# A change to a kernel

A Trainium2 kernel in raw Bass. Each change is traced through the code before it is run; then its result is given, and at the end why.

## The inputs

From the reference program:

~~~python
D_MODEL = 1024
BATCH = 1
SEQ = 4096
DEPTH = 1
N_MEM = 256
D_MIX = D_MODEL
D_GLA = D_MIX // 2
GLA_HEADS = 4
GLA_DK = (D_GLA // 2) // GLA_HEADS
GLA_DV = D_GLA // GLA_HEADS
GLA_RANK = 16
GLA_NORMALIZER = 16.0
CHUNK = 64
D_POOL = D_MIX // 4
POOL_WINDOWS = (2, 4, 8, 16)
POOL_GROUP = D_POOL // len(POOL_WINDOWS)
D_MEM = D_MIX - D_GLA - D_POOL
MEM_HEADS = 4
MEM_DH = D_MEM // MEM_HEADS
EPS = 1e-6
SPLIT_SIZES = (
    GLA_HEADS * GLA_DK,
    GLA_HEADS * GLA_DK,
    D_GLA,
    GLA_RANK,
    D_GLA,
    D_POOL,
    D_POOL,
    D_MEM,
    D_MEM,
)
D_IN = int(sum(SPLIT_SIZES))
SPLIT_IDX = [int(i) for i in np.cumsum(SPLIT_SIZES)[:-1]]
kernel_name = "hybrid_gla_pool_memxattn_block"
_drawn_inputs = setup_inputs
def setup_inputs(seed: int = 0) -> dict:
    key = jax.random.key(seed)
    ks = jax.random.split(key, 14)
    f = jnp.float32
    return {
        "x": jax.random.normal(ks[0], (BATCH, SEQ, D_MODEL), f),
        "mem": jax.random.normal(ks[1], (BATCH, N_MEM, D_MODEL), f),
        "norm_g": 1.0 + 0.02 * jax.random.normal(ks[2], (D_MODEL,), f),
        "w_in": jax.random.normal(ks[3], (D_MODEL, D_IN), f) * D_MODEL ** -0.5,
        "w_gk_up": jax.random.normal(ks[4], (GLA_RANK, GLA_HEADS * GLA_DK), f) * GLA_RANK ** -0.5,
        "b_gk": 0.01 * jax.random.normal(ks[5], (GLA_HEADS * GLA_DK,), f),
        "gla_norm_g": 1.0 + 0.02 * jax.random.normal(ks[6], (GLA_DV,), f),
        "pool_w": jax.random.normal(ks[7], (len(POOL_WINDOWS), POOL_GROUP, POOL_GROUP), f) * POOL_GROUP ** -0.5,
        "pool_scale": 1.0 + 0.02 * jax.random.normal(ks[8], (D_POOL,), f),
        "mem_norm_g": 1.0 + 0.02 * jax.random.normal(ks[9], (D_MODEL,), f),
        "w_mem_kv": jax.random.normal(ks[10], (D_MODEL, 2 * D_MEM), f) * D_MODEL ** -0.5,
        "w_out": jax.random.normal(ks[11], (D_MIX, D_MODEL), f) * D_MIX ** -0.5,
        "final_g": 1.0 + 0.02 * jax.random.normal(ks[12], (D_MODEL,), f),
    }
def setup_inputs(seed=0):
    import zlib
    import numpy as np
    out = dict(_drawn_inputs(seed))
    spreads = {}
    factors = {'norm_g': 3.26,
     'b_gk': 52.401,
     'gla_norm_g': 194.51,
     'pool_scale': 110.64,
     'mem_norm_g': 63.144,
     'final_g': 24.219}
    for name, (base, spread) in spreads.items():
        noise = np.random.default_rng([zlib.crc32(name.encode()), seed]).standard_normal(out[name].shape)
        drawn = base * np.exp(spread * noise) if base else spread * noise
        out[name] = __import__('jax').numpy.asarray(drawn.astype(out[name].dtype))
    for name, factor in factors.items():
        out[name] = (out[name] * factor).astype(out[name].dtype)
    return out
~~~

## The kernel

This version passes the check below. Parts that the changes do not touch are left out, as marked.

~~~python
from contextlib import ExitStack
import numpy as np
import concourse.bass as bass
from concourse import mybir
ALU = mybir.AluOpType
ACT = mybir.ActivationFunctionType
AX = mybir.AxisListType
F32 = mybir.dt.float32
F16 = mybir.dt.float16
I32 = mybir.dt.int32
BF16 = mybir.dt.bfloat16
P = 128
D = 1024
KT = D // P
TB = 256
NT = TB // P
CHUNK = 64
NC = TB // CHUNK
HEADS = 4
DK = 64
DV = 128
RANK = 16
NPAIR = HEADS // 2
NMEM = 256
MT = NMEM // P
# ... lines 26 to 41 left out
O_X, O_XS, O_MIX, O_T, O_U, O_QB = 0, 8192, 24576, 32768, 41216, 43392
O_KD, O_KE, O_V, O_GATE, O_MHL = 47488, 49536, 51584, 55680, 63872
O_KAB, O_ST, O_S, O_Y, O_QM, O_SG, O_TP, O_END = 72064, 76160, 80256, 85376, 89472, 91520, 95616, 103808
QK, GV, UM, GG, PM = range(5)
NPROD = 7
# ... lines 47 to 62 left out
STAGES = 3
# ... lines 64 to 86 left out
def hybrid_block(nc, xt, x, memt, w_qk, w_v, w_qm, w_g, w_p, w_ut, w_gk_up, vecs, pool_w, counts, w_mem, w_out,
                 final_g, out):
    NB = xt.shape[0]
    ctx = ExitStack()
    with ctx:
        def sb(name, shape, dt):
            return ctx.enter_context(nc.sbuf_tensor(name, shape, dt))
        def sem(name):
            return ctx.enter_context(nc.semaphore(name))
        wres = sb("wres", [P, 2 * NPROD, 2 * 4 * 256], F16)
        wv = sb("wv", [P, 2, KT, 512], F16)
        ring = sb("ring", [P, SLOTS, 2 * 4 * 256], F16)
        wlr = sb("wlr", [P, KT, 2 * RANK], F16)
        arena = sb("arena", [P, O_END // 4], F32)
        ident = sb("ident", [P, P], F32)
        ident16 = sb("ident16", [P, P], F16)
# ... lines 103 to 106 left out
        kst = sb("kst", [P, NPAIR, 2, 2, NMEM], F16)
        vm = sb("vm", [P, 2, MT, 256], F16)
# ... lines 109 to 113 left out
        dec = sb("dec", [P, NPAIR, NC], F32)
# ... lines 115 to 125 left out
        def view(off, shape, dt):
            size = int(np.prod(shape)) * (2 if dt in (F16, BF16) else 4)
# ... lines 128 to 137 left out
        gg_d = nc.dram_tensor("gate_parts", (P, NPROD + 1, 2048), F16).ap()
        pm_d = nc.dram_tensor("side_parts", (P, NPROD + 1, 2048), F16).ap()
        fold_d = nc.dram_tensor("fold_parts", (P, KT, 256), F32).ap()
        wo_d = nc.dram_tensor("out_parts", (P, 2, 4, 2, 2, 512), F16).ap()
        xb = view(O_X, [KT, TB], F32)
        xs = view(O_XS, [2, 2, 4, 512], F16)
# ... lines 144 to 155 left out
        phl = [view(O_T + 4096 + 2048 * b, [2, 2, NMEM], F16) for b in range(2)]
        ub = view(O_U, [2, HALO + TB], F32)
        qb = view(O_QB, [NPAIR, 2, TB], F32)
        kd = view(O_KD, [NPAIR, TB], F32)
        ke = view(O_KE, [NPAIR, TB], F32)
# ... lines 161 to 163 left out
        mhl = view(O_MHL, [2, KT, TB], F16)
        pt = view(O_XS + 8192, [NPAIR, 8, TB], F16)
        ket = view(O_KAB, [NT, HEADS, DK], F32)
        sT = view(O_ST, [NT, 2 * NPAIR, P], F32)
        S = view(O_S, [NC + 1, NPAIR, P], F32)
        yb = view(O_Y, [D], F32)
        qst = view(O_QM, [NPAIR, 2, TB], F16)
# ... lines 171 to 180 left out
        rg16 = [wres[:, 8:10, :].rearrange("p s c -> p (s c)"), view(O_TP, [4096], F16)]
# ... lines 182 to 197 left out
        spare = [view(o, [2048], F16) for o in (O_SG, O_KAB, O_V)]
        wot = [ap.rearrange("p (h r c) -> p h r c", h=2, r=2)
               for ap in (spare[1], spare[2], spare[0], fg[:, :].bitcast(F16))]
# ... lines 201 to 237 left out
            return xb[:, 4 * k:4 * k + 4, t * P:(t + 1) * P]
        def x_part(r, b):
            return xs[:, b // 4, r, b % 4, :].rearrange("p (k t) -> p k t", k=4)
        def cut(ap, t):
            return ap[:, :, t * P:(t + 1) * P]
# ... lines 243 to 249 stand in the diff
        def region3(g, name):
            return region(g, name).rearrange("p (j t) -> p j t", j=2)
        def col(n):
            return sca[:, n:n + 1]
        sw, iw, sc_in = sca[:, 0:5], sca[:, 8:13], sca[:, 16:21]
# ... lines 255 to 265 left out
        c_out = {QK: (qtmp, kd), UM: (ub[:, :, HALO:], qtmp), GG: (gate[:, 0:2, :], gate[:, 2:4, :]),
                 PM: (gate[:, 4:6, :], gate[:, 6:8, :])}
        d_vec, d_late, d_up, d_mem, d_wut, d_x, d_res, d_store = (
            sem(n) for n in ("d_vec", "d_late", "d_up", "d_mem", "d_wut", "d_x", "d_res", "d_store"))
        d_slot = [sem(f"d_slot{s}") for s in range(SLOTS)]
# ... lines 271 to 276 stand in the diff
            sem(n) for n in ("built", "ident_ok", "zeroed", "kept", "mem_sq", "mem_sum", "mem_ms", "mem_rs",
                             "mem_n"))
        mem_kv, fold_done, fold_out = (sem(n) for n in ("mem_kv", "fold_done", "fold_out"))
        max_in, w_sq, w_tot, tops, o_sq2 = (sem(n) for n in ("max_in", "w_sq", "w_tot", "tops", "o_sq2"))
        g_ready, w_scaled, kv_scaled, o_scaled = (sem(n) for n in ("g_ready", "w_scaled", "kv_scaled", "o_scaled"))
        hi_vk, lo_vk, hi_o, lo_o, hi_wv, lo_wv, hi_lr, lo_lr = (
            sem(n) for n in ("hi_vk", "lo_vk", "hi_o", "lo_o", "hi_wv", "lo_wv", "hi_lr", "lo_lr"))
        hi_c, lo_c, cb_ok = (sem(n) for n in ("hi_c", "lo_c", "cb_ok"))
        pe_f = {QK: sem("pe_qk"), UM: sem("pe_um"), GG: sem("pe_gg"), PM: sem("pe_pm")}
        cp = {QK: sem("cp_qk"), UM: sem("cp_um"), GG: sem("cp_gg"), PM: sem("cp_pm")}
        ad = {QK: sem("ad_qk"), UM: sem("ad_um"), GG: sem("ad_gg"), PM: sem("ad_pm")}
# ... lines 288 to 294 stand in the diff
            sem(n) for n in ("ket_out", "p_exp", "p_hi", "rb_st", "x_hi", "o_sq", "o_st", "m_hi"))
# ... lines 296 to 303 stand in the diff
        m_st, sc_ok, cut_ok = (sem(n) for n in ("m_st", "sc_ok", "cut_ok"))
        d_tail = [sem(f"d_tail{t}") for t in range(NT)]
        half_max, y_gain, y_end = (sem(n) for n in ("half_max", "y_gain", "y_end"))
        block = ctx.enter_context(nc.Block())
        def run_blocks(eng, step, tail):
            step(0, True, False, False)
            step(1, False, True, False)
            step(2, False, False, False)
            step(3, False, False, False)
            with eng.Fori(WHOLE, NB - 1) as i:
                step(i, False, False, False)
            step(NB - 1, False, False, True)
            tail(NB)
# ... lines 317 to 331 left out
        def _(sp):
# ... lines 333 to 344 left out
            def gates_in(chunks):
                for c in chunks:
                    to_slot(GG_SLOT[c], gg_d[:, c, :])
            def sides_in(chunks):
                for c in chunks:
                    to_slot(PM_SLOT[c], pm_d[:, c, :])
# ... lines 351 to 358 stand in the diff
                for c in cs:
                    to_slot(WHOLE_SLOT[g][c], dram[:, KEPT[g][c], :])
            def tile_in(k):
                if k >= STAGES:
                    sp.wait_ge(o_sq2, k - STAGES + 1)
                sp.dma_start(stage[k % STAGES], w_out[:, k, :]).then_inc(d_tile[k % STAGES], 16)
            def tile_again(k):
                n = AGAIN_STAGE[k % 4]
                if k >= 4:
                    sp.wait_ge(lo_o, k - 3)
                elif n == STAGES:
                    sp.wait_ge(pe_pv, 1)
# ... lines 371 to 376 stand in the diff
            def made_out(n):
                g, c = MADE[n]
                sp.wait_ge(lo_c, COMBINED + n + 1)
                dram = (gg_d if g == GG else pm_d)[:, c, :].rearrange("p (r k c) -> p r k c", r=2, k=4)
                for r in range(2):
                    sp.dma_start(dram[:, r, :, :], place[n][:, r, :, :]).then_inc(d_new if n else d_new0, 16)
# ... lines 383 to 398 left out
            def step(i, first, second, last):
                if not last:
# ... lines 401 to 404 left out
                else:
                    sp.wait_ge(x_lo, x_base(NB))
                    for t in range(NT):
                        sp.dma_start(yt[t], x[(NB - 1) * TB + t * P:(NB - 1) * TB + (t + 1) * P, :]).then_inc(d_tail[t], 16)
                if first:
                    sp.wait_ge(fold_out, 4)
                    sp.dma_start(fold_d, rum[:, :, 0:256]).then_inc(d_fold, 16)
                    sp.wait_ge(lo_wv, 2)
                    sp.wait_ge(lo_c, LATER[QK] + 4)
                    sp.wait_ge(lo_lr, 1)
                    for n in range(STAGES):
                        tile_in(n)
# ... lines 417 to 428 stand in the diff
                if is_whole(i):
                    if second:
                        for k in range(KT):
                            if k < 4:
                                tile_again(k + 4)
# ... lines 434 to 444 left out
                    sp.wait_ge(pe_f[GG], 3 * i + 3)
                    out_in(((0, 1), (0, 2), (0, 3), (1, 1)))
                    sp.wait_ge(pe_f[PM], 3 * i + 3)
# ... lines 448 to 452 left out
                else:
                    sp.wait_ge(pe_f[GG], 3 * i + 1)
                    sides_in((1, 2, 3))
                    sp.wait_ge(pe_f[GG], 3 * i + 2)
                    sides_in((4, 5, 6))
                    residual(i - 1, 0)
                    sp.wait_ge(pe_f[GG], 3 * i + 3)
                    out_in(((1, 0),))
                    sp.wait_ge(pe_f[PM], 3 * i + 1)
                    out_in(((0, 0), (0, 1), (0, 2)))
                    sp.wait_ge(pe_f[PM], 3 * i + 2)
# ... lines 464 to 469 stand in the diff
                    sp.wait_ge(pe_out, 4 * i - 1)
                    whole_in(GG, gg_d, (0, 1, 2))
                    whole_in(PM, pm_d, (3,))
                    sp.wait_ge(pe_out, 4 * i)
                    whole_in(GG, gg_d, (3,))
                    whole_in(PM, pm_d, (0, 1, 2))
                elif not last:
# ... lines 477 to 481 left out
                store(i - 1, 1)
            def tail(n):
                r = (n - 1) * TB
                sp.wait_ge(y_end, 1)
                sp.dma_start(out[r:r + P, :], yt[0]).then_inc(d_store, 16)
# ... lines 487 to 493 stand in the diff
                pe.wait_ge(sq_add, 3 * (n + 1))
                nc.tensor.matmul(bank[3][:, 0:TB], ones[:, :], sq[:, 0, :], start=True, stop=True).then_inc(pe_rb, 1)
            def total(g):
                pe.wait_ge(w_sq, 2 * (g + 1))
                nc.tensor.matmul(all_w[g], ones[:, :], w_top[:, 2 * g:2 * g + 1], start=True, stop=False)
# ... lines 499 to 503 left out
            def memory_kv():
                pe.wait_ge(d_mem, 32)
                pe.wait_ge(mem_n, KT)
                for j in range(2):
                    for k in range(KT):
                        mm = nc.tensor.matmul(bank[6][:, j * NMEM:(j + 1) * NMEM], wmraw[:, k, j * P:(j + 1) * P],
                                              memb[:, k, :], start=k == 0, stop=k == KT - 1)
                mm.then_inc(mem_kv, 1)
                pe.wait_ge(lr_out, 1)
                rms_sum(1)
                for j in range(MT):
                    for k in range(KT):
                        mm = nc.tensor.matmul(bank[7][:, j * 256:(j + 1) * 256], memb[:, k, j * P:(j + 1) * P],
                                              wmraw[:, k, 256:512], start=k == 0, stop=k == KT - 1)
                mm.then_inc(mem_kv, 1)
            def fold_pool():
                pe.wait_ge(d_wut, 16)
                pe.wait_ge(d_up, 32)
                for n in range(KT // 2):
                    if n >= 2:
                        pe.wait_ge(fold_out, n - 1)
                    for k in (2 * n, 2 * n + 1):
                        for g in range(2):
                            mm = nc.tensor.matmul(bank[4 + 2 * (n % 2)][:, (k % 2) * 256 + g * P:(k % 2) * 256 + g * P + P],
                                                  wut[:, k, g * P:(g + 1) * P], pwb[:, g, :], start=True, stop=True)
                    mm.then_inc(fold_done, 1)
# ... lines 530 to 534 left out
            def split(ap, tiles, parts):
                last = (tiles - 1, 2)
                for k in range(tiles):
                    for n, (a, b) in enumerate(((0, 0), (0, 1), (1, 0))):
                        lhs, rhs = parts(k, a, b)
                        mm = nc.tensor.matmul(ap, lhs, rhs, start=k == 0 and n == 0, stop=(k, n) == last)
                return mm
            def whole(i, g, row, b):
                for j in range(2):
                    ap = bank[b][:, j * TB:(j + 1) * TB]
                    for k in range(KT):
# ... lines 546 to 551 left out
                        for n, (p, r) in enumerate(((0, 0), (0, 1), (1, 0))):
                            mm = nc.tensor.matmul(ap, whole_parts[g][c][:, p, k % 4, j * P:(j + 1) * P],
                                                  xs[:, 0, r, q:q + 2, (k % 4) * P:(k % 4 + 1) * P],
                                                  start=k == 0 and n == 0, stop=k == KT - 1 and n == 2)
                mm.then_inc(pe_f[g], 1 + row)
            def product(i, g, c, b, name):
# ... lines 558 to 567 left out
                for j in range(2):
                    ap = region(g, name)[:, j * P:(j + 1) * P]
                    for k in range(4):
                        for n, (p, r) in enumerate(((0, 0), (0, 1), (1, 0))):
                            mm = nc.tensor.matmul(ap, w[:, p, k, j * P:(j + 1) * P], x_part(r, b)[:, k, :],
                                                  start=fresh and j == 0 and k == 0 and n == 0, stop=k == 3 and n == 2,
                                                  skip_group_check=True)
                return mm
            def phase(i, g, n):
# ... lines 577 to 581 left out
                for c, b, name in PHASES[n]:
                    mm = product(i, g, c, b, name)
                mm.then_inc(pe_f[g], 1)
# ... lines 585 to 587 left out
            def out_proj(j, n, arrived=None):
                t, h = n // 2, n % 2
                if n == 0:
                    pe.wait_ge(m_hi, j + 1)
                    pe.wait_ge(m_lo, j + 1)
# ... lines 593 to 599 left out
            def mix_sum(n):
                pe.wait_ge(mmax_ok, n + 1)
# ... lines 602 to 606 left out
            def step(i, first, second, last):
# ... lines 608 to 614 left out
                for r in range(2):
                    for half in range(2):
                        for g in range(4):
# ... lines 618 to 620 left out
                            mm = nc.tensor.matmul(bank[3][32 * g:32 * g + 32, 0:TB], wlr[:, k, :], rhs,
                                                  start=r == 0 and half == 0, stop=r == 1 and half == 1)
                mm.then_inc(pe_lr, 1)
# ... lines 624 to 636 left out
                else:
                    pe.wait_ge(mix_g, 2 * i)
                for j in range(2):
                    mm = nc.tensor.matmul(bank[5][:, j * TB:(j + 1) * TB], up4[:, j * P:(j + 1) * P],
                                          lrs[:, :], start=True, stop=True)
                mm.then_inc(pe_logit, 1)
# ... lines 643 to 668 left out
                elif is_whole(i):
# ... lines 670 to 675 left out
                    pe.wait_ge(mix_m, i)
# ... lines 677 to 691 left out
                else:
                    pe.wait_ge(mix_m, i)
# ... lines 694 to 709 left out
                    if not last:
                        rms_sum(i + 1)
                    pe.wait_ge(ad[QK], 4 * (i + 1))
                    values(0).then_inc(pe_v, 1)
                    values(1).then_inc(pe_v, 1)
                pe.wait_ge(ke_ok, i + 1)
                pe.wait_ge(kd_ok, i + 1)
                pe.wait_ge(q_ok, 2 * (i + 1))
# ... lines 718 to 724 stand in the diff
                        n = t * NPAIR + p
                        mm = nc.tensor.transpose(bank[4][:, n * P:(n + 1) * P], ke[:, p, t * P:(t + 1) * P],
                                                 ident[:, :])
                mm.then_inc(pe_ket, 1)
                for t in range(NT):
                    for p in range(NPAIR):
                        n = t * NPAIR + p
                        for odd in range(2):
                            for h in range(2):
                                r = slice(64 * h, 64 * h + 64)
                                c = slice((2 * t + odd) * CHUNK, (2 * t + odd + 1) * CHUNK)
                                mm = nc.tensor.matmul(bank[6 + h][64 * odd:64 * odd + 64, n * CHUNK:(n + 1) * CHUNK],
                                                      kd[r, p, c], qb[r, p, h, c], start=True, stop=True,
                                                      skip_group_check=True)
                mm.then_inc(pe_sc, 1)
                def mem_scores(n):
                    t, p, b = n // NPAIR, n % NPAIR, 2 + n % 2
                    if n == 0:
                        pe.wait_ge(qm_lo, 2 * (i + 1))
                    if n == 1 and not last:
# ... lines 745 to 747 left out
                    for h in range(2):
                        for r in range(2):
                            mm = nc.tensor.matmul(bank[b][:, h * NMEM:(h + 1) * NMEM], qst[:, p, h, t * P:(t + 1) * P],
                                                  kst[:, p, h, r, :], start=r == 0, stop=r == 1)
                    mm.then_inc(pe_ms, 1)
                def states(t):
                    for p in range(NPAIR):
                        for odd in range(2):
                            for e in range(2):
                                rows, h = slice(64 * odd, 64 * odd + 64), 2 * p + e
                                n = t * NPAIR + p
                                mm = nc.tensor.matmul(bank[5 - odd][64 * e:64 * e + 64, n * DV:(n + 1) * DV],
# ... lines 760 to 775 stand in the diff
                            nc.tensor.matmul(bank[b][:, h * TB + t * P:h * TB + (t + 1) * P],
                                             v[:, t, (2 * p + h) * DV:(2 * p + h + 1) * DV],
                                             sT[:, t, 2 * p + h, :], start=t == 0 and h == 0, stop=False,
                                             skip_group_check=True)
                    o3 = bank[b][:, :].rearrange("p (h t) -> p h t", h=2)
                    for c in range(NC):
                        mm = nc.tensor.matmul(o3[:, :, c * CHUNK:(c + 1) * CHUNK], S[:, c, p, :],
                                              qb[:, p, :, c * CHUNK:(c + 1) * CHUNK], start=False,
                                              stop=c == NC - 1, skip_group_check=True)
                    mm.then_inc(pe_o, 1)
                def head_ms(p):
                    pe.wait_ge(o_sq, 2 * i + p + 1)
                    nc.tensor.matmul(bank[6 + p][:, :], ones[:, :], osq[p], start=True,
                                     stop=True).then_inc(pe_msq, 1)
                def quarter(n):
                    if not first:
                        out_proj(i - 1, n, i)
# ... lines 793 to 798 left out
                quarter(0)
# ... lines 800 to 803 left out
                if first:
                    pe.wait_ge(w_scaled, 5)
                states(0)
                states(1).then_inc(pe_st, 1)
                quarter(1)
# ... lines 809 to 831 stand in the diff
                        for n, (a, b) in enumerate(((0, 0), (0, 1), (1, 0))):
# ... lines 833 to 839 stand in the diff
                    head_ms(0)
# ... lines 841 to 847 stand in the diff
                mix_sum(n - 1)
                for q, b in enumerate((4, 5, 2, 3)):
                    t, h = q // 2, q % 2
                    for k in range(KT):
                        if q == 0 and k % 2 == 0:
                            pe.wait_ge(m_hi, n + k // 2)
                            pe.wait_ge(m_lo, n + k // 2)
                        for j, (p, r) in enumerate(((0, 0), (0, 1), (1, 0))):
                            mm = nc.tensor.matmul(bank[b][:, :], mhl[:, p, k, t * P:(t + 1) * P],
                                                  wo[h][k // 2][:, r, k % 2, :], start=k == 0 and j == 0,
                                                  stop=k == KT - 1 and j == 2)
                    mm.then_inc(pe_out, 1)
            for i in range(NB):
                step(i, i == 0, i == 1, i == NB - 1)
            tail(NB)
        @block.scalar
        def _(act):
# ... lines 865 to 869 left out
            def mem_squares():
                act.wait_ge(d_mem, 32)
                act.wait_ge(xn_ok, 2)
# ... lines 873 to 898 left out
            def x_plain(n):
                if not isinstance(n, int) or n:
                    act.wait_ge(pe_v, 2 * n)
                    act.wait_ge(pe_f[PM], 3 * n)
                for k in range(2):
                    act.wait_ge(xn_ok, 2 * n + k + 1)
# ... lines 905 to 907 left out
            def x_mixed(n, b):
                m = X_READY[b] - 2
                if b == SG3:
                    act.wait_ge(pe_pv, n)
                act.wait_ge(sg_ok, 4 * n - 4 * WHOLE + m)
                nc.scalar.activation(x_part(0, b), sg[(m - 1) % 2], ACT.Copy).then_inc(x_hi, 1)
            def weights_hi(g, chunks):
                act.wait_ge(w_scaled, g + 1)
                for c in chunks:
                    nc.scalar.activation(whole_parts[g][c][:, 0, :, :], block_of(g, c // 2, c % 2), ACT.Copy,
                                         scale=sw[:, g:g + 1]).then_inc(hi_c, 1)
            def made_hi(n):
# ... lines 920 to 925 left out
                if c == 6 and n >= 8:
                    act.wait_ge(pe_f[g], 3 * WHOLE)
                nc.scalar.activation(place[n][:, 0, :, :], made_from(n), ACT.Copy, scale=sw[:, g:g + 1]).then_inc(hi_c, 1)
            def first_row(i, g):
                act.wait_ge(pe_f[g], 3 * i + 1)
# ... lines 931 to 936 left out
            def values_hi():
                act.wait_ge(kv_scaled, 1)
                nc.scalar.activation(vm[:, 0, :, :], vraw, ACT.Copy, scale=s_v).then_inc(hi_vk, 1)
# ... lines 940 to 950 left out
            def tile_square(k):
                act.wait_ge(d_tile[k % STAGES], 16 * (k // STAGES + 1))
                if k:
                    act.wait_ge(o_sq2, k)
                nc.scalar.activation(shadow, stage[k % STAGES], ACT.Square, scale=o_gain[:, k:k + 1],
# ... lines 956 to 965 left out
            def early_copies(i, g):
                act.wait_ge(pe_f[g], 3 * i + 1)
                nc.scalar.activation(tp[LANE[g]][0], region3(g, "a"), ACT.Copy, scale=scale[g][0]).then_inc(cp[g], 1)
                nc.scalar.activation(tp[LANE[g]][1], region3(g, "b"), ACT.Copy, scale=scale[g][1]).then_inc(cp[g], 1)
            def second_copy(i, g):
                act.wait_ge(pe_f[g], 3 * i + 2)
                nc.scalar.activation(tp[LANE[g]][2], region3(g, "a"), ACT.Copy, scale=scale[g][0]).then_inc(cp[g], 1)
            def third_copy(i, g):
                act.wait_ge(pe_f[g], 3 * i + 3)
# ... lines 975 to 997 left out
            def step(i, first, second, last):
                act.wait_ge(pe_lr, i + 1)
                if not first:
                    act.wait_ge(mix_g, 2 * i)
# ... lines 1002 to 1009 left out
                elif is_whole(i):
# ... lines 1011 to 1017 left out
                    act.wait_ge(pe_pv, i)
# ... lines 1019 to 1086 left out
                elif is_whole(i):
# ... lines 1088 to 1096 left out
                    act.wait_ge(mix_m, i)
# ... lines 1098 to 1104 left out
                    act.wait_ge(m_lo, i)
# ... lines 1106 to 1110 left out
                    act.wait_ge(mix_p, i)
# ... lines 1112 to 1131 left out
                else:
# ... lines 1133 to 1139 left out
                    if not last:
                        act.wait_ge(m_lo, i)
# ... lines 1142 to 1149 left out
                    if not last:
# ... lines 1151 to 1168 left out
                def p_exp_of(n):
                    act.wait_ge(max_ok, 4 * i + n + 1)
                    nc.scalar.activation(nm[:, 2 * n:2 * n + 2], mx[:, 2 * n:2 * n + 2], ACT.Copy,
                                         scale=sc_neg).then_inc(nmax_ok, 1)
                    act.wait_ge(nmax_ok, 4 * i + n + 1)
                    if n >= 2:
                        act.wait_ge(p_lo, 4 * i + n - 1)
# ... lines 1176 to 1182 stand in the diff
                                                 accum_out=psum_p[:, 2 * n + h:2 * n + h + 1])
                    a.then_inc(p_exp, 1)
# ... lines 1185 to 1191 stand in the diff
                    a.then_inc(p_hi, 1)
                def raw_gate(n):
                    if first:
                        g = GG if n < 2 else PM
                        act.wait_ge(pe_f[g], 1 + 2 * (n % 2))
# ... lines 1197 to 1210 left out
                elif not last:
# ... lines 1212 to 1227 left out
                for p, b in ((0, 5), (1, 4)):
                    act.wait_ge(pe_o, 2 * i + p + 1)
# ... lines 1230 to 1236 left out
                if not last and not is_whole(i + 1):
                    x_mixed(i + 1, SG3)
                    x_mixed(i + 1, SG1)
                for p in range(NPAIR):
                    act.wait_ge(pe_msq, 2 * i + p + 1)
# ... lines 1242 to 1245 left out
                if not last and not is_whole(i + 1):
                    x_mixed(i + 1, SG2)
                    x_mixed(i + 1, SG4)
            def tail(n):
                act.wait_ge(m_st, 4 * n)
                act.wait_ge(pe_out, 4 * (n - 1))
                for k in range(0, KT, 2):
                    nc.scalar.activation(mhl[:, 0, k:k + 2, :], mixed[:, k:k + 2, :], ACT.Copy, scale=s_m).then_inc(m_hi, 1)
                norm_y(n - 2, 1)
                added, norms = 4 * n, 6 * (n - 1)
                act.wait_ge(y_add, added + 2)
                nc.scalar.activation(junk, yt[0], ACT.Square, accum_out=ysum[:, 0:1]).then_inc(y_nm, 1)
                act.wait_ge(y_nm, norms + 1)
                nc.scalar.activation(yr[:, 1:2], ysum[:, 0:1], ACT.Ln, bias=eps[:, 0:1], scale=1.0 / D).then_inc(y_nm, 1)
                act.wait_ge(y_nm, norms + 2)
                nc.scalar.activation(yr[:, 0:1], yr[:, 1:2], ACT.Exp, scale=-0.5).then_inc(y_nm, 1)
                act.wait_ge(y_add, added + 3)
                act.wait_ge(y_nm, norms + 3)
                nc.scalar.activation(junk[:, 0:512], yt[1][:, 0:512], ACT.Square,
                                     accum_out=last_sum[:, 0:1]).then_inc(y_nm, 1)
                act.wait_ge(y_add, added + 4)
                nc.scalar.activation(junk[:, 512:], yt[1][:, 512:], ACT.Square,
                                     accum_out=last_sum[:, 1:2]).then_inc(y_nm, 1)
                act.wait_ge(y_nm, norms + 5)
                act.wait_ge(y_gain, 1)
                nc.scalar.activation(last_root, last_sum[:, 1:2], ACT.Ln, bias=last_bias, scale=1.0 / D).then_inc(y_nm, 1)
                act.wait_ge(y_nm, norms + 6)
                nc.scalar.activation(last_root, last_root, ACT.Exp, scale=-0.5).then_inc(y_nm, 1)
                act.wait_ge(y_nm, norms + 7)
                act.wait_ge(y_gain, 2)
                nc.scalar.activation(yt[1][:, 0:512], yt[1][:, 0:512], ACT.Copy, scale=last_root).then_inc(y_nm, 1)
                act.wait_ge(y_nm, norms + 8)
                r = (n - 1) * TB + P
                act.dma_start(out[r:r + P, 0:512], yt[1][:, 0:512]).then_inc(d_store, 16)
            run_blocks(act, step, tail)
        @block.vector
        def _(dve):
# ... lines 1283 to 1306 left out
            def weights_lo(g, chunks):
                for c in chunks:
# ... lines 1309 to 1317 left out
            def second_row(i, g):
                dve.wait_ge(pe_f[g], 3 * i + 3)
# ... lines 1320 to 1354 left out
            def normalise(n):
                dve.wait_ge(rb_st, 2 * n + 2)
                for k in range(KT):
                    a = nc.vector.scalar_tensor_tensor(xb[:, k, :], xb[:, k, :], gx[:, k:k + 1], sq[:, 1, :],
                                                       ALU.mult, ALU.mult)
                    if k % (KT // 2) == KT // 2 - 1:
                        a.then_inc(xn_ok, 1)
# ... lines 1362 to 1391 left out
            def mixed_lo(n):
                dve.wait_ge(m_hi, n + 1)
                nc.vector.scalar_tensor_tensor(mhl[:, 1, :, :], mixed, s_m, mhl[:, 0, :, :], ALU.mult,
                                               ALU.subtract).then_inc(m_lo, 1)
# ... lines 1396 to 1408 left out
                dve.wait_ge(y_nm, 6 * j + 3 * t + 3)
                nc.vector.scalar_tensor_tensor(yb, yb, yr[:, 0:1], fg[:, :], ALU.mult, ALU.mult).then_inc(y_ok, 1)
            for n in range(4):
                nc.vector.memset(nm[:, n:n + 1], 0.0).then_inc(y_add, 1)
            def step(i, first, second, last):
# ... lines 1414 to 1420 stand in the diff
                dve.wait_ge(z_ok, 2 * (i + 1))
                if first:
                    weights_scale(GV)
                    values_w_lo(0)
                    second_row(i, QK)
# ... lines 1426 to 1449 left out
                elif is_whole(i):
# ... lines 1451 to 1463 left out
                    dve.wait_ge(pe_msq, 2 * i)
# ... lines 1465 to 1475 left out
                else:
# ... lines 1477 to 1479 left out
                    dve.wait_ge(pe_msq, 2 * i)
# ... lines 1481 to 1485 left out
                else:
                    dve.wait_ge(pe_o, 2 * i)
# ... lines 1488 to 1495 left out
                if first:
# ... lines 1497 to 1519 left out
                    nc.vector.scalar_tensor_tensor(vm[:, 1, :, :], vraw, s_v, vm[:, 0, :, :], ALU.mult,
# ... lines 1521 to 1588 left out
                if not first:
                    queries_lo()
                    if not last:
# ... lines 1592 to 1595 left out
                def masked(h):
# ... lines 1597 to 1605 left out
                    a.then_inc(sT_ok, 1)
                def mem_max(n):
                    dve.wait_ge(pe_ms, 4 * i + n + 1)
                    nc.vector.tensor_reduce(mx[:, 2 * n:2 * n + 2], bank[2 + n % 2][:, :].rearrange("p (h m) -> p h m", h=2),
                                            AX.X, ALU.max).then_inc(max_ok, 1)
                def p_norm(n):
                    dve.wait_ge(p_exp, 4 * i + n + 1)
                    nc.vector.reciprocal(rsum[:, 2 * n:2 * n + 2], psum_p[:, 2 * n:2 * n + 2]).then_inc(rs_ok, 1)
                def p_low(n):
                    dve.wait_ge(p_hi, 4 * i + n + 1)
                    for h in range(2):
                        a = nc.vector.scalar_tensor_tensor(phl[n % 2][:, 1, h, :], pr[n % 2][:, h, :],
                                                           rsum[:, 2 * n + h:2 * n + h + 1], phl[n % 2][:, 0, h, :],
                                                           ALU.mult, ALU.subtract)
                    a.then_inc(p_lo, 1)
                def state(c):
# ... lines 1622 to 1625 left out
                        dve.wait_ge(dec_ok, i + 1)
                    else:
                        dve.wait_ge(s_ok, 4 * i + c)
                    for p in range(NPAIR):
                        n = t * NPAIR + p
                        a = nc.vector.scalar_tensor_tensor(
# ... lines 1632 to 1644 stand in the diff
                    nc.vector.tensor_tensor(osq[p], osq[p], gate[:, 2 * p:2 * p + 2, :], ALU.mult).then_inc(og_ok, 1)
                    dve.wait_ge(og_ok, 2 * i + p + 1)
                    nc.vector.tensor_tensor(mixed[:, 2 * p:2 * p + 2, :], bank[b][:, :].rearrange("p (a t) -> p a t", a=2),
                                            osq[p], ALU.mult).then_inc(mix_g, 1)
                def rows(n):
                    if not first:
# ... lines 1651 to 1663 left out
                    p_norm(1)
                p_low(1)
                rows(0)
                mem_max(2)
                mem_max(3)
                if first:
# ... lines 1670 to 1688 stand in the diff
                    rows(2)
                if first:
                    head(0, 5)
                    head(1, 4)
                dve.wait_ge(gate_out, 2 * (i + 1))
                dve.wait_ge(pooled, 4 * (i + 1))
                nc.vector.tensor_tensor(mixed[:, 4:6, :], ub[:, :, HALO:], gate[:, 4:6, :], ALU.mult).then_inc(mix_p, 1)
                dve.wait_ge(pe_pv, i + 1)
                nc.vector.scalar_tensor_tensor(mixed[:, 6:8, :], bank[2][:, :].rearrange("p (a t) -> p a t", a=2), i_v,
                                               gate[:, 6:8, :], ALU.mult, ALU.mult).then_inc(mix_m, 1)
                if last:
                    dve.wait_ge(mix_p, i + 1)
                    dve.wait_ge(mix_m, i + 1)
# ... lines 1702 to 1708 left out
                dve.wait_ge(mix_p, i + 1)
                dve.wait_ge(mix_m, i + 1)
                dve.wait_ge(mix_g, 2 * (i + 1))
                if last:
# ... lines 1713 to 1715 left out
                    nc.vector.tensor_tensor(mmax[:, 1:2], mmax[:, 2:3], mmax[:, 3:4], ALU.max).then_inc(mmax_ok, 1)
                    rows(2)
                else:
                    nc.vector.tensor_reduce(mmax[:, 1:2], mixed, AX.XY, ALU.max,
                                            apply_absolute_value=True).then_inc(mmax_ok, 1)
                    if not first:
                        norm_rows(i - 1, 1)
            def tail(n):
                mixed_scale(n - 1, sc_last)
                for k in range(0, KT, 2):
                    dve.wait_ge(m_hi, n + k // 2)
                    nc.vector.scalar_tensor_tensor(mhl[:, 1, k:k + 2, :], mixed[:, k:k + 2, :], s_m, mhl[:, 0, k:k + 2, :],
                                                   ALU.mult, ALU.subtract).then_inc(m_lo, 1)
                add_rows(n - 2, 3)
                norm_rows(n - 2, 1)
                dve.wait_ge(sc_ok, n)
                added, norms = 4 * n, 6 * (n - 1)
                for q, b in enumerate((4, 5, 2, 3)):
                    t, c = q // 2, slice(512 * (q % 2), 512 * (q % 2) + 512)
                    if q % 2 == 0:
                        dve.wait_ge(d_tail[t], 16)
                    dve.wait_ge(pe_out, 4 * (n - 1) + q + 1)
                    nc.vector.scalar_tensor_tensor(yt[t][:, c], bank[b][:, :], sc_last, yt[t][:, c], ALU.mult,
                                                   ALU.add).then_inc(y_add, 1)
                    if q == 1:
                        dve.wait_ge(y_add, added + 2)
                        dve.wait_ge(y_nm, norms + 3)
                        nc.vector.scalar_tensor_tensor(yt[0], yt[0], yr[:, 0:1], fg[:, :], ALU.mult,
                                                       ALU.mult).then_inc(y_end, 1)
                    if q == 2:
                        dve.wait_ge(y_nm, norms + 4)
                        nc.vector.tensor_scalar(last_bias, last_sum[:, 0:1], 1.0 / D, EPS, ALU.mult, ALU.add).then_inc(y_gain, 1)
                        nc.vector.tensor_tensor(yt[1][:, 0:512], yt[1][:, 0:512], fg[:, 0:512], ALU.mult).then_inc(y_gain, 1)
                dve.wait_ge(y_add, added + 4)
                dve.wait_ge(y_nm, norms + 7)
                nc.vector.scalar_tensor_tensor(yt[1][:, 512:], yt[1][:, 512:], last_root, fg[:, 512:], ALU.mult,
                                               ALU.mult).then_inc(y_end, 1)
            run_blocks(dve, step, tail)
        @block.gpsimd
        def _(pool):
# ... lines 1756 to 1767 left out
            nc.gpsimd.tensor_copy(ident16[:, :], ident[:, :]).then_inc(built, 1)
# ... lines 1769 to 1784 left out
            def x_begin(n):
                pool.wait_ge(xn_ok, 2 * (n + 1))
# ... lines 1787 to 1844 left out
            def step(i, first, second, last):
                if makes_gates(i):
                    pool.wait_ge(lo_c, COMBINED)
                    combine(GG, range(4))
                    combine(PM, range(4))
                if makes_queries(i):
                    pool.wait_ge(d_raw, 64)
                    combine(QK, range(4))
                if first:
                    pool.wait_ge(x_sq, 2)
                    fold_rows(3)
                elif not second and not last:
                    pool.wait_ge(x_sq, i + 2)
                    fold_rows(3 * (i + 1))
                if makes_queries(i):
                    pool.wait_ge(d_raw, 128)
                    combine(UM, range(4))
                windows(i)
                if not last:
                    x_begin(i + 1)
                    pool.wait_ge(pe_o, 2 * (i + 1))
                    pool.wait_ge(s_ok, 4 * (i + 1))
                    nc.gpsimd.tensor_tensor(idle[:, 2:3], eps[:, 0:1], eps[:, 1:2], ALU.add)
                    nc.gpsimd.tensor_copy(S[:, 0, :, :], S[:, NC, :, :]).then_inc(s_carry, 1)
                    if not is_whole(i + 1):
                        x_end(i + 1)
            run_blocks(pool, step, lambda n: None)
# ... lines 1872 to 1918 left out
~~~

## The check

Each version is built for the chip and then run in the instruction-level simulator with its race detector on. The run must end, and the outputs must be finite and agree with the reference within bounds. A version can fail by a data race, a semaphore race, a deadlock, NaN or inf, wrong values, a read of memory that it has not written, or a refusal by the build. The simulator fills memory that was never written with NaN and refuses most reads of bytes that still belong to an earlier tile.

## Change 1, to the kernel above

~~~diff
--- before.py
+++ after.py
@@ -243,7 +243,6 @@
         bank = [ctx.enter_context(nc.psum_tensor(f"bank{i}", [P, 512], F32)) for i in range(8)]
         kraw = bank[6][:, :].rearrange("p (a b) -> p a b", a=NPAIR)
         vraw = bank[7][:, :].rearrange("p (a b) -> p a b", a=MT)
-        b16 = {i: bank[i][:, :].bitcast(F16) for i in (6, 7)}
         def region(g, name):
             n, c = REGION[name]
             return bank[BANKS[g][n]][:, c:c + 256]
@@ -271,6 +270,7 @@
         d_kept, d_fold, d_fg, d_new, d_new0, d_raw = (
             sem(n) for n in ("d_kept", "d_fold", "d_fg", "d_new", "d_new0", "d_raw"))
         d_tile = [sem(f"d_tile{n}") for n in range(STAGES + 1)]
+        d_turn = [sem(f"d_turn{n}") for n in range(2)]
         d_wot = [sem(f"d_wot{n}") for n in range(4)]
         d_wqk, d_wv, d_wqm, d_wg, d_wp = (sem(n) for n in ("d_wqk", "d_wv", "d_wqm", "d_wg", "d_wp"))
         built, ident_ok, zeroed, kept, mem_sq, mem_sum, mem_ms, mem_rs, mem_n = (
@@ -288,7 +288,7 @@
         qm_hi, qm_lo = (sem(n) for n in ("qm_hi", "qm_lo"))
         pe_lr, pe_logit, pe_v, pe_out, pe_ket, pe_sc, pe_ms, pe_st, pe_rb = (
             sem(n) for n in ("pe_lr", "pe_logit", "pe_v", "pe_out", "pe_ket", "pe_sc", "pe_ms", "pe_st", "pe_rb"))
-        pe_pt, pe_o, pe_msq, pe_pv = (sem(n) for n in ("pe_pt", "pe_o", "pe_msq", "pe_pv"))
+        pe_o, pe_msq, pe_pv = (sem(n) for n in ("pe_o", "pe_msq", "pe_pv"))
         lr_out, sp_ok, ex_ok, v_out, gate_out, y_nm, x_sq = (
             sem(n) for n in ("lr_out", "sp_ok", "ex_ok", "v_out", "gate_out", "y_nm", "x_sq"))
         ket_out, p_exp, p_hi, rb_st, x_hi, o_sq, o_st, m_hi = (
@@ -296,8 +296,8 @@
         z_ok, gk_ok, b_ok, bl_ok, q_ok, dec_ok, kd_ok, ke_ok, pooled, y_add, y_ok = (
             sem(n) for n in ("z_ok", "gk_ok", "b_ok", "bl_ok", "q_ok", "dec_ok", "kd_ok", "ke_ok", "pooled",
                              "y_add", "y_ok"))
-        sT_ok, max_ok, nmax_ok, rs_ok, s_ok, pt_out, xn_ok, og_ok, mix_g, mix_m, mix_p, mmax_ok, m_lo = (
-            sem(n) for n in ("sT_ok", "max_ok", "nmax_ok", "rs_ok", "s_ok", "pt_out", "xn_ok", "og_ok",
+        sT_ok, max_ok, nmax_ok, rs_ok, s_ok, xn_ok, og_ok, mix_g, mix_m, mix_p, mmax_ok, m_lo = (
+            sem(n) for n in ("sT_ok", "max_ok", "nmax_ok", "rs_ok", "s_ok", "xn_ok", "og_ok",
                              "mix_g", "mix_m", "mix_p", "mmax_ok", "m_lo"))
         w_sum, halo_ok, sq_add, p_lo, x_lo, m_all, s_carry, sg_ok = (
             sem(n) for n in ("w_sum", "halo_ok", "sq_add", "p_lo", "x_lo", "m_all", "s_carry", "sg_ok"))
@@ -351,8 +351,8 @@
             def out_in(pairs):
                 for h, q in pairs:
                     to_slot(WO_SLOT[h][q], wo_d[:, h, q, :, :, :].rearrange("p r k c -> p (r k c)"))
-            def keep_parts(g, dram):
-                for c in range(4):
+            def keep_parts(g, dram, chunks):
+                for c in chunks:
                     sp.wait_ge(lo_c, LATER[g] + c + 1)
                     sp.dma_start(dram[:, KEPT[g][c], :], ring[:, WHOLE_SLOT[g][c], :]).then_inc(d_kept, 16)
             def whole_in(g, dram, cs):
@@ -371,6 +371,12 @@
                 else:
                     sp.wait_ge(o_sq2, AGAIN_AFTER[k])
                 sp.dma_start(stage[n], w_out[:, k, :]).then_inc(d_tile[n], 16)
+            def turn(i, n):
+                t, p = n // NPAIR, n % NPAIR
+                sp.wait_ge(p_hi, 4 * i + n + 1)
+                sp.wait_ge(p_lo, 4 * i + n + 1)
+                sp.dma_start_transpose(out=pt[:, p, :, t * P:(t + 1) * P],
+                                       in_=phl[n % 2].rearrange("p r h m -> p (r h m)")).then_inc(d_turn[n % 2], 16)
             def tile_out(k):
                 sp.wait_ge(lo_o, k + 1)
                 sp.dma_start(wo_d[:, :, k // 2, :, k % 2, :], wot[k % 4]).then_inc(d_wot[k % 4], 16)
@@ -417,12 +423,17 @@
                     sp.wait_ge(lo_c, LATER[UM] + 4)
                     sp.wait_ge(d_fold, 16)
                     sp.dma_start(rp, w_p).then_inc(d_wp, 16)
-                    keep_parts(GG, gg_d)
+                    keep_parts(GG, gg_d, range(4))
                     for n in range(STAGES, 2 * STAGES):
                         tile_in(n)
-                    keep_parts(PM, pm_d)
-                    for n in range(2 * STAGES, KT):
-                        tile_in(n)
+                    keep_parts(PM, pm_d, (0, 1))
+                    turn(0, 0)
+                    turn(0, 1)
+                    keep_parts(PM, pm_d, (2, 3))
+                    tile_in(2 * STAGES)
+                    turn(0, 2)
+                    turn(0, 3)
+                    tile_in(2 * STAGES + 1)
                     for k in range(4):
                         tile_again(k)
                     return
@@ -464,6 +475,8 @@
                     out_in(((0, 3), (1, 1), (1, 2)))
                     sp.wait_ge(pe_f[PM], 3 * i + 3)
                     out_in(((1, 3),))
+                for n in range(4):
+                    turn(i, n)
                 store(i - 1, 0)
                 residual(i - 1, 1)
                 if second or makes_gates(i):
@@ -487,7 +500,9 @@
                 sp.wait_ge(y_end, 2)
                 sp.dma_start(out[r + P:r + TB, 512:], yt[1][:, 512:]).then_inc(d_store, 16)
                 sp.wait_ge(d_store, 16 * (NT * n + 1))
-            run_blocks(sp, step, tail)
+            for i in range(NB):
+                step(i, i == 0, i == 1, i == NB - 1)
+            tail(NB)
         @block.tensor
         def _(pe):
             def rms_sum(n):
@@ -718,7 +733,6 @@
                 pe.wait_ge(ad[UM], 4 * (i + 1))
                 if not first:
                     pe.wait_ge(ad[PM], 4 * (i + 1))
-                    pe.wait_ge(pt_out, 4 * i)
                     pe.wait_ge(mix_g, 2 * i)
                 for t in range(NT):
                     for p in range(NPAIR):
@@ -760,16 +774,6 @@
                                                       ket[rows, t, h, :], v[rows, t, h * DV:(h + 1) * DV],
                                                       start=True, stop=True, skip_group_check=True)
                     return mm
-                def turn_p(n, b):
-                    pe.wait_ge(p_hi, 4 * i + n + 1)
-                    pe.wait_ge(p_lo, 4 * i + n + 1)
-                    for h in range(2):
-                        for m in range(MT):
-                            for r in range(2):
-                                j = (h * MT + m) * 2 + r
-                                mm = nc.tensor.transpose(b16[b][:, j * P:(j + 1) * P],
-                                                         phl[n % 2][:, r, h, m * P:(m + 1) * P], ident16[:, :])
-                    mm.then_inc(pe_pt, 1)
                 def head_out(p, b):
                     for t in range(NT):
                         for h in range(2):
@@ -809,23 +813,20 @@
                 if first:
                     pe.wait_ge(cp[GG], 4)
                     whole(i, PM, 0, 0)
-                pe.wait_ge(sT_ok, 2 * i + 1)
-                turn_p(0, 6)
-                pe.wait_ge(sT_ok, 2 * i + 2)
-                turn_p(1, 7)
                 quarter(2)
                 if first:
                     pe.wait_ge(ad[GG], 4)
                     whole(i, PM, 1, 1)
-                pe.wait_ge(pt_out, 4 * i + 1)
-                turn_p(2, 6)
-                pe.wait_ge(pt_out, 4 * i + 2)
-                turn_p(3, 7)
+                pe.wait_ge(sT_ok, 2 * i + 1)
+                pe.wait_ge(sT_ok, 2 * i + 2)
                 pe.wait_ge(s_ok, 4 * i + 3)
                 head_out(0, 5)
                 pe.wait_ge(s_ok, 4 * i + 4)
                 head_out(1, 4)
-                pe.wait_ge(pt_out, 4 * i + 4)
+                if not last:
+                    quarter(3)
+                for turned in d_turn:
+                    pe.wait_ge(turned, 32 * (i + 1))
                 pe.wait_ge(p_exp, 4 * i + 3)
                 for p in range(NPAIR):
                     for m in range(MT):
@@ -833,7 +834,7 @@
                             for h in range(2):
                                 c = (2 * p + h) * 64
                                 mm = nc.tensor.matmul(bank[2][64 * h:64 * h + 64, p * TB:(p + 1) * TB],
-                                                      vm[:, a, m, c:c + 64], pt[:, p, (h * MT + m) * 2 + b, :],
+                                                      vm[:, a, m, c:c + 64], pt[:, p, (b * 2 + h) * MT + m, :],
                                                       start=m == 0 and n == 0, stop=m == MT - 1 and n == 2)
                 mm.then_inc(pe_pv, 1)
                 if last:
@@ -841,7 +842,6 @@
                     head_ms(1)
                     quarter(3)
                 else:
-                    quarter(3)
                     head_ms(0)
                     head_ms(1)
             def tail(n):
@@ -1176,7 +1176,7 @@
                     else:
                         act.wait_ge(pooled, 4 * (i + 1))
                         if not first:
-                            act.wait_ge(pe_pt, 4 * i)
+                            act.wait_ge(d_turn[n], 32 * i)
                     for h in range(2):
                         a = nc.scalar.activation(pr[n % 2][:, h, :], bank[2 + n % 2][:, h * 256:(h + 1) * 256], ACT.Exp,
                                                  bias=nm[:, 2 * n + h:2 * n + h + 1], scale=sc_ms,
@@ -1185,7 +1185,7 @@
                 def p_hi_of(n):
                     act.wait_ge(rs_ok, 4 * i + n + 1)
                     if n >= 2:
-                        act.wait_ge(pe_pt, 4 * i + n - 1)
+                        act.wait_ge(d_turn[n % 2], 32 * i + 16)
                     for h in range(2):
                         a = nc.scalar.activation(phl[n % 2][:, 0, h, :], pr[n % 2][:, h, :], ACT.Copy,
                                                  scale=rsum[:, 2 * n + h:2 * n + h + 1])
@@ -1414,7 +1414,8 @@
                 dve.wait_ge(pe_logit, i + 1)
                 if not first:
                     dve.wait_ge(p_lo, 4 * i)
-                    dve.wait_ge(pe_pt, 4 * i)
+                    for turned in d_turn:
+                        dve.wait_ge(turned, 32 * i)
                 for j in range(2):
                     nc.vector.tensor_scalar(tm[:, j, :], bank[5][:, j * TB:(j + 1) * TB], b_gk[:, j:j + 1], None,
                                             ALU.add).then_inc(z_ok, 1)
@@ -1632,13 +1633,6 @@
                             S[:, c + 1, p, :], S[:, c, p, :], dec[:, p, c:c + 1],
                             bank[5 - odd][:, n * DV:(n + 1) * DV], ALU.mult, ALU.add)
                     a.then_inc(s_ok, 1)
-                def pt_copy(n, b):
-                    t, p = n // NPAIR, n % NPAIR
-                    dve.wait_ge(pe_pt, 4 * i + n + 1)
-                    if not first:
-                        dve.wait_ge(pe_f[PM], 3 * (i + 1))
-                    nc.vector.tensor_copy(pt[:, p, :, t * P:(t + 1) * P],
-                                          b16[b].rearrange("p (a b) -> p a b", b=P)).then_inc(pt_out, 1)
                 def head(p, b):
                     dve.wait_ge(gate_out, 2 * i + 1)
                     dve.wait_ge(o_st, 4 * i + 2 * p + 2)
@@ -1670,19 +1664,15 @@
                     weights_lo(PM, (2, 3))
                 state(0)
                 state(1)
-                pt_copy(0, 6)
                 p_norm(2)
                 p_norm(3)
                 p_low(2)
                 p_low(3)
                 rows(1)
                 state(2)
-                pt_copy(1, 7)
                 state(3)
-                pt_copy(2, 6)
                 if not first:
                     norm_rows(i - 1, 0)
-                pt_copy(3, 7)
                 if not last:
                     dve.wait_ge(xn_ok, 2 * (i + 2))
                 if not last:
~~~

### Trace

1. Hunks in order, no judgement.
- `b16`, the fp16 view of banks 6 and 7, goes.
- Two semaphores `d_turn` arrive; `pe_pt` and `pt_out` go.
- `keep_parts` takes a chunk list.
- SP gains `turn(i, n)`: `dma_start_transpose` from `phl[n % 2]` to `pt[:, p, :, t*P:(t+1)*P]`, +16 on `d_turn[n % 2]`.
- SP's first step interleaves turns with `keep_parts(PM)` and `tile_in(6)`, `tile_in(7)`; later steps run four turns before `store(i - 1, 0)`.
- SP's loop becomes a Python loop.
- PE loses the `pt_out` wait before the `ke` transposes, and `turn_p`. `quarter(3)` moves ahead of the `pt` product except in the last block, and the `pt` index becomes `(b * 2 + h) * MT + m`.
- ACT's two `pe_pt` waits become `d_turn` waits; so does DVE's at the step's start.
- DVE loses `pt_copy`.

2. Is the transpose legal, and is the layout right? `phl[b]` is [128, 2, 2, 256] fp16, flattened to 1024 columns, 2048 bytes. `pt` is [2, 8, 256] fp16, so the out operand is [128, 8, 128]. The Trainium skill asks of a DMA transpose a HWDGE queue, an SBUF destination, 2-byte data and a partition count that is a multiple of 16. SP, `pt`, F16 and 128 meet these. Offset `O_XS + 8192` = 16384 and `t*P` = 256 bytes keep 32-byte alignment. Column block `(r h m)/128` is (r*2+h)*2 + m/128, since m holds two blocks of 128. The reader's `(b * 2 + h) * MT + m` with `MT` = 2 and b as the hi/lo part gives the same number. The old order was (h*MT+m)*2+r; writer and reader changed together.

3. Are two transposing streams in flight at once? Every `turn` sits on SP. The printed ACT DMA (`out[r:r + P, 0:512]`) is plain. One stream only.

4. Can different increments meet one `d_turn` wait? `d_turn[0]` takes turns 0 and 2. Turn (i,2) waits `p_hi` ≥ 4i+3, which `p_hi_of(2)` raises only after `act.wait_ge(d_turn[0], 32i+16)`. So turn 0 has landed in full before turn 2 issues. Turn (i+1,0) waits `p_hi` ≥ 4i+5, and `p_exp_of(0)` of that step waits `d_turn[0]` ≥ 32(i+1). By hand, i=0: 16, 32; i=1: waits 32, then 48, 64; i=15: waits 480, then 496, ends at 512. PE waits 32(i+1) on both. At most one DMA per semaphore is in flight, which answers the skill's warning about shared DMA semaphores.

5. Is `phl` overwritten while a turn reads it? `p_hi_of(2)` waits turn 0, and `p_low(2)` waits that `p_hi`. In the next step `p_exp_of(n)`, n = 0 or 1 (the else of `if n >= 2`, so index `d_turn[n]` is in range), waits 32i before `p_hi_of`. DVE writes `tm` after both semaphores reach 32i. ACT work gated by `pe_lr` ≥ i+1 also follows, since PE waited for the turns before the previous product.

6. Is `pt` overwritten while something reads it? `pt` is the second half of `xs`, bytes 16384 to 24575, read by `x_part(r, b)` for b ≥ 4. The removed `pt_copy` held `dve.wait_ge(pe_f[PM], 3 * (i + 1))`. SP now has `sp.wait_ge(pe_f[PM], 3 * i + 3)` in both the whole and the ordinary branch, ahead of the turns. PE completes matmuls in program order, so that wait also covers the previous block's `pt` reads. After the product, `x_mixed` at SG3 waits `pe_pv`. In block 0, `whole` reads `xs[:, 0, ...]`, the other half. Whether start-up buffers lie in this half is in lines left out; `tile_again` waits `pe_pv` for its fourth stage, which fits one stage sharing it.

7. Does PE lose an ordering with the `pt_out` waits? Before the `ke` transposes, `pt_out` ≥ 4i protected banks 6 and 7 from `pt_copy` reads, which are gone. Those banks are next written by the score matmuls; `head` waits `o_st`, which follows ACT's reads of the previous block's `head_ms` output, before raising `mix_g`, and PE still waits `mix_g` ≥ 2i. Within a block, both `sT_ok` waits stand before `head_out`, so the score banks are read before `head_ms` writes 6 and 7.

8. Does the earlier `quarter(3)` collide? Its bank is in lines left out. Formerly `pt_out` ≥ 4i+4 stood ahead, implying `p_exp` ≥ 4i+4, that is, bank 3 fully read. Now the nearest wait is `s_ok` ≥ 4i+4. DVE runs `p_low(3)` before `state(2)` and `state(3)`, and `p_low(3)` waits `p_hi` ≥ 4i+4, which follows `p_exp` 4i+4. So bank 3 is free anyway. Bank 2 and banks 4, 5 were excluded already, because the old `quarter(3)` ran while the product and head outputs were still unread there. The last of its weights, `out_in(((1, 3),))`, issue before the turns in the ordinary branch.

9. Can a wait cycle form in a middle block, i=7? SP: `pe_f[PM]` ≥ 24, then turns needing `p_lo` up to 32. DVE reaches `p_low(3)` before `rows(1)` and `norm_rows(6, 0)`, so it needs neither `store(6, 0)` nor `residual(6, 1)`. ACT's `p_hi_of(2)` and `p_hi_of(3)` need only turns 0 and 1. PE's `quarter(3)` may need `rows(1)` or `rows(2)` to free a bank; both come without `pe_pv`. In block 15 `rows(2)` follows `mix_m`, and there `quarter(3)` stays after the product. No cycle appears.

10. And in block 0? `keep_parts(PM, (0, 1))` precedes turns 0 and 1. DVE runs `p_low(1)` before `weights_lo(PM, (2, 3))`, which matches `keep_parts(PM, (2, 3))` coming after. `tile_in(6)` waits `o_sq2` ≥ 4, `tile_in(7)` waits ≥ 5. Tile 7 arrives only after turn 3, which needs `p_hi` 4; a `tile_square(7)` ahead of `p_hi_of(3)` on ACT would hang. That ACT order is in lines left out. Nothing printed shows it, and the split of the two tiles around turns 2 and 3 is consistent with the safe order. `tile_again`'s `pe_pv` wait comes after all four turns are issued.

11. Does unrolling SP alter anything? `run_blocks` gave blocks 0 to 3, a register loop, then NB-1. NB = 4096/256 = 16; the Python loop passes the same flags, and PE already runs this way. Sixteen iterations with integer offsets keep the same wait values.

12. Do the removed names have printed users left? No printed line keeps `b16`, `pe_pt`, `pt_out` or `turn_p`. `ident16` stays written but is no longer read.

13. Weighing. No printed line fails. The riskiest new access is the DMA write into `pt` over `xs`, closed by `sp.wait_ge(pe_f[PM], 3 * i + 3)`, with PE's `pe.wait_ge(turned, 32 * (i + 1))` closing the read. What remains is block 0: ACT's tile order against the turns (a hang) and start-up data in `pt`'s bytes (a race), neither visible. The forecast is a pass.

Verdict before the run: it passes the check (chance of passing: 76 in 100).

### Result

The version passed the check. It also gave the right result on a Trainium2 chip.

## Why change 1 passed

A near version failed with a semaphore race:

~~~text
SemaphoreRace: Activation (I-15726) waits for semaphore $126 d_turn >= 16, which can be met by SP (I-96) (incremented it to 16) and also by SP (I-99) (incremented it to 32): on hardware the wait may pass after either.
~~~

From that version to this one (the hunks that bear on the fault; 2 others are left out):

~~~diff
--- before.py
+++ after.py
@@ -271,5 +271,5 @@
             sem(n) for n in ("d_kept", "d_fold", "d_fg", "d_new", "d_new0", "d_raw"))
         d_tile = [sem(f"d_tile{n}") for n in range(STAGES + 1)]
-        d_turn = sem("d_turn")
+        d_turn = [sem(f"d_turn{n}") for n in range(2)]
         d_wot = [sem(f"d_wot{n}") for n in range(4)]
         d_wqk, d_wv, d_wqm, d_wg, d_wp = (sem(n) for n in ("d_wqk", "d_wv", "d_wqm", "d_wg", "d_wp"))
@@ -377,5 +377,5 @@
                 sp.wait_ge(p_lo, 4 * i + n + 1)
                 sp.dma_start_transpose(out=pt[:, p, :, t * P:(t + 1) * P],
-                                       in_=phl[n % 2].rearrange("p r h m -> p (r h m)")).then_inc(d_turn, 16)
+                                       in_=phl[n % 2].rearrange("p r h m -> p (r h m)")).then_inc(d_turn[n % 2], 16)
             def tile_out(k):
                 sp.wait_ge(lo_o, k + 1)
@@ -824,5 +826,6 @@
                 if not last:
                     quarter(3)
-                pe.wait_ge(d_turn, 64 * (i + 1))
+                for turned in d_turn:
+                    pe.wait_ge(turned, 32 * (i + 1))
                 pe.wait_ge(p_exp, 4 * i + 3)
                 for p in range(NPAIR):
@@ -1174,5 +1177,5 @@
                         act.wait_ge(pooled, 4 * (i + 1))
                         if not first:
-                            act.wait_ge(d_turn, 64 * i)
+                            act.wait_ge(d_turn[n], 32 * i)
                     for h in range(2):
                         a = nc.scalar.activation(pr[n % 2][:, h, :], bank[2 + n % 2][:, h * 256:(h + 1) * 256], ACT.Exp,
@@ -1183,5 +1186,5 @@
                     act.wait_ge(rs_ok, 4 * i + n + 1)
                     if n >= 2:
-                        act.wait_ge(d_turn, 16 * (4 * i + n - 1))
+                        act.wait_ge(d_turn[n % 2], 32 * i + 16)
                     for h in range(2):
                         a = nc.scalar.activation(phl[n % 2][:, 0, h, :], pr[n % 2][:, h, :], ACT.Copy,
@@ -1412,5 +1415,6 @@
                 if not first:
                     dve.wait_ge(p_lo, 4 * i)
-                    dve.wait_ge(d_turn, 64 * i)
+                    for turned in d_turn:
+                        dve.wait_ge(turned, 32 * i)
                 for j in range(2):
                     nc.vector.tensor_scalar(tm[:, j, :], bank[5][:, j * TB:(j + 1) * TB], b_gk[:, j:j + 1], None,
~~~

The place most likely to break is the completion count of the transposing DMAs. Turns 0 and 1 of a block can be in flight together: each waits only for its own `p_hi` and `p_lo`, and SP does not wait for turn 0 before issuing turn 1. ACT, however, must learn that turn 0 alone has landed before `p_hi_of(2)` overwrites `phl[0]`.

The near version counted all turns on one `d_turn` and waited `16 * (4 * i + n - 1)`. The message names that wait, `d_turn >= 16`, as one that I-96 (to 16) and I-99 (to 32) can both meet; these are likely turns 0 and 1.

Here `then_inc(d_turn[n % 2], 16)` gives each `phl` buffer its own count, and `act.wait_ge(d_turn[n % 2], 32 * i + 16)` can be met in block i only by turn n-2. Turn n on the same semaphore needs `p_hi` ≥ 4i+n+1, which ACT raises after that wait. The next block's first turn on it follows `act.wait_ge(d_turn[n], 32 * i)`.

The rule, one semaphore per in-flight slot, comes from the Trainium skill's DMA page, which says increments of two DMAs sharing a semaphore can fill each other's count. The message states the same for this wait.

The trace in hindsight. The forecast was right. Step 4 decided it: at most one turn is in flight per semaphore, and its sequence 16, 32, 48, 64 up to 512 recounts correctly.



Step 10 rested on unseen ACT order (`tile_square(7)` against `p_hi_of(3)`), step 6 on unseen start-up buffers in `pt`'s bytes, and step 8 on the unseen bank of `quarter(3)`. The pass settles the hang doubt and shows no race in the simulator; the chip's right result is reported separately.

To carry over. When PE transposes become DMA transposes out of alternating buffers, check for each wait that every increment it does not count is ordered after the wait or after the increments it counts; one semaphore per in-flight buffer does this here.
